# A change to a kernel

A Trainium2 kernel in Tile for eight cores. Each change is traced through the code before it is run; then its result is given, and at the end why.

## The inputs

From the reference program:

~~~python
D_MODEL = 1024
BATCH = 1
SEQ = 512
DEPTH = 2
GRID_W = 64
NA_HEADS = 8
NA_HEAD_DIM = 64
NA_WIN_ROWS = 8
NA_WIN_COLS = 16
NA_WIDTH = NA_HEADS * NA_HEAD_DIM
MLA_HEADS = 8
MLA_Q_RANK = 384
MLA_KV_RANK = 256
MLA_NOPE_DIM = 64
MLA_ROPE_DIM = 32
MLA_V_DIM = 64
MLA_WIDTH = MLA_HEADS * MLA_V_DIM
ROPE_BASE = 10000.0
Q_BLOCK = 128
N_EXPERTS = 16
EC_CAPACITY = 2
EXPERT_FF = 1024
PLE_DIM = 256
RMS_EPS = 1e-6
IN_SPLITS = [NA_WIDTH, NA_WIDTH, NA_WIDTH, MLA_Q_RANK, MLA_KV_RANK, MLA_ROPE_DIM, D_MODEL, D_MODEL]
IN_COLS = sum(IN_SPLITS)
IN_CUTS = [int(c) for c in np.cumsum(IN_SPLITS)[:-1]]
kernel_name = "hybrid_na_mla_ec_moe_encoder"
_drawn_inputs = setup_float32
def setup_float32(seed: int = 0) -> dict:
    key = jax.random.key(0)
    ks = jax.random.split(key, 24)
    def nrm(k, shape, scale):
        return jax.random.normal(k, shape, jnp.float32) * scale
    def gain(k, shape):
        return 1.0 + 0.01 * jax.random.normal(k, shape, jnp.float32)
    L, D = DEPTH, D_MODEL
    return {
        "x": nrm(ks[0], (BATCH, SEQ, D), 1.0),
        "p": nrm(ks[1], (DEPTH, BATCH, SEQ, PLE_DIM), 1.0),
        "norm_mix": gain(ks[2], (L, D)),
        "w_in": nrm(ks[3], (L, D, IN_COLS), D ** -0.5),
        "na_rpb": nrm(ks[4], (L, NA_HEADS, 2 * NA_WIN_ROWS - 1, 2 * NA_WIN_COLS - 1), 0.02),
        "mla_q_norm": gain(ks[5], (L, MLA_Q_RANK)),
        "mla_wq_up": nrm(ks[6], (L, MLA_Q_RANK, MLA_HEADS * (MLA_NOPE_DIM + MLA_ROPE_DIM)), MLA_Q_RANK ** -0.5),
        "mla_kv_norm": gain(ks[7], (L, MLA_KV_RANK)),
        "mla_wkv_up": nrm(ks[8], (L, MLA_KV_RANK, MLA_HEADS * (MLA_NOPE_DIM + MLA_V_DIM)), MLA_KV_RANK ** -0.5),
        "w_na_o": nrm(ks[9], (L, NA_WIDTH, D), NA_WIDTH ** -0.5),
        "w_mla_o": nrm(ks[10], (L, MLA_WIDTH, D), MLA_WIDTH ** -0.5),
        "w_out": nrm(ks[11], (L, D, D), D ** -0.5),
        "norm_moe": gain(ks[12], (L, D)),
        "w_router": nrm(ks[13], (L, D, N_EXPERTS), D ** -0.5),
        "moe_w1": nrm(ks[14], (L, N_EXPERTS, D, EXPERT_FF), D ** -0.5),
        "moe_w3": nrm(ks[15], (L, N_EXPERTS, D, EXPERT_FF), D ** -0.5),
        "moe_w2": nrm(ks[16], (L, N_EXPERTS, EXPERT_FF, D), EXPERT_FF ** -0.5),
        "norm_ple": gain(ks[17], (L, D)),
        "ple_gate_w": nrm(ks[18], (L, D, D), D ** -0.5),
        "ple_w": nrm(ks[19], (L, PLE_DIM, D), PLE_DIM ** -0.5),
        "norm_final": gain(ks[20], (D,)),
    }
def setup_float32(seed=0):
    import zlib
    import numpy as np
    out = dict(_drawn_inputs(seed))
    spreads = {}
    factors = {'norm_mix': 8.0,
     'na_rpb': 8.0,
     'mla_q_norm': 8.0,
     'mla_kv_norm': 8.0,
     'norm_moe': 4.176,
     'norm_ple': 185.445,
     'norm_final': 200.0}
    for name, (base, spread) in spreads.items():
        noise = np.random.default_rng([zlib.crc32(name.encode()), seed]).standard_normal(out[name].shape)
        drawn = base * np.exp(spread * noise) if base else spread * noise
        out[name] = __import__('jax').numpy.asarray(drawn.astype(out[name].dtype))
    for name, factor in factors.items():
        out[name] = (out[name] * factor).astype(out[name].dtype)
    return out
def setup_inputs():
    return {k: jnp.asarray(v).astype(jnp.bfloat16) for k, v in setup_float32(0).items()}
~~~

## The kernel

This version passes the check below. Parts that the changes do not touch are left out, as marked.

~~~python
import numpy as np
import ml_dtypes
import concourse.bass as bass
from concourse import mybir
BF = mybir.dt.bfloat16
F16 = mybir.dt.float16
F32 = mybir.dt.float32
A = mybir.AluOpType
AF = mybir.ActivationFunctionType
AX = mybir.AxisListType
CORES = ("core_a", "core_b", "hbm")
# ... lines 12 to 19 stand in the diff
        "x": (None, CORES, None),
        "p": (None, None, CORES, None),
        "na_rpb": (None, CORES, None, None),
# ... lines 23 to 28 left out
BLK_START = [0, 8, 24, 32]
KIND_OF_BLK = [0, 1, 1, 2]
KIND_DELTA = [0, -8, -16]
def _tables():
    t = {}
    t["ident"] = np.eye(128, dtype=np.float32)
    misc = np.zeros((128, 128), np.float32)
# ... lines 36 to 46 stand in the diff
        for qc in range(16):
            col = 16 * j + qc
# ... lines 49 to 77 left out
def kernel(tc, ins, outs):
    nc = tc.nc
    tabs = _tables()
    dram = {k: nc.inline_tensor(v, name="tab_" + k) for k, v in tabs.items()}
    pid = nc.sync.partition_id()
    rpb_pad = nc.dram_tensor("rpb_pad", [2, 15, 64], BF, kind="Internal")
    out = outs[0]
    with tc.sbuf_pool(name="const", bufs=1) as cp, tc.sbuf_pool(name="wts", bufs=1) as wp, \
            tc.sbuf_pool(name="work", bufs=1) as sp, tc.psum_pool(name="ps", bufs=8) as pp, \
            tc.manual_schedule(engines={E.PE, E.Activation, E.DVE, E.Pool, E.SP}):
        def psum():
            return pp.tile([128, 512], F32, name="bank", tag="bank")
        def t2(name, shape=(128, 8, 64), dt=F32):
            return sp.tile(list(shape), dt, name=name, tag="t2", bufs=NT2)
        ident = cp.tile([128, 128], F32, name="ident")
        identb = cp.tile([128, 128], BF, name="identb")
        identh = cp.tile([128, 128], F16, name="identh")
        misc = cp.tile([128, 128], F32, name="misc")
        thr = cp.tile([128, 15, 64], BF, name="thr")
        rope = cp.tile([128, 2, 64], F32, name="rope")
# ... lines 98 to 105 stand in the diff
        mhalf = cp.tile([64, 2], F32, name="mhalf")
        wrout = cp.tile([128, 2, 8, 16], BF, name="wrout")
        rpbs = cp.tile([15, 2, 64], BF, name="rpbs")
        bias_t = [cp.tile([128, 3, 256], BF, name=f"bias{i}") for i in range(2)]
# ... lines 110 to 122 left out
        def gated(d):
            if gate_ins[0] is not None:
                tc.add_manual_dep(d.ins, gate_ins[0], mybir.DependencyInfo(mybir.DependencyClass.Sync, mybir.DependencyReason.DATA), reason="pace")
        def wchunk(name, src, tag="w", bufs=NW, shape=(128, 8, 512)):
            t = wp.tile(list(shape), BF, name=name, tag=tag, bufs=bufs)
            gated(nc.sync.dma_start(out=t[:], in_=src))
            return t
# ... lines 130 to 148 stand in the diff
        def load_out(l):
            wo = kp(ins["w_out"][l])
            W[l]["out"] = [wchunk(f"wout{l}_{i}", wo[:, :, 512 * i:512 * i + 512]) for i in range(2)]
        def load_moe(l, e, names):
            d = W[l].setdefault(f"moe{e}", {})
            for n in names:
                src = kp(ins["moe_" + n][l, e])
                d[n] = [wchunk(f"{n}_{l}_{e}_{i}", src[:, :, 512 * i:512 * i + 512]) for i in range(2)]
        def load_ple(l):
            src = kp(ins["ple_gate_w"][l])
# ... lines 159 to 186 stand in the diff
        nc.vector.memset(bones[:], 0.0)
        nc.vector.memset(bones[0:64, 0:64], 1.0)
# ... lines 189 to 196 left out
        def split(src, shape, name, lo=True, scale=None):
            hi = sp.tile(shape, F16, name=name + "_hi", tag=name + "_hi")
            if scale is None:
                nc.scalar.copy(hi[:], src)
            else:
                nc.scalar.mul(hi[:], src, scale)
            if not lo:
                return [hi]
            lw = sp.tile(shape, F16, name=name + "_lo", tag=name + "_lo")
            if scale is None:
                nc.vector.tensor_sub(lw[:], src, hi[:])
            else:
                nc.vector.scalar_tensor_tensor(out=lw[:], in0=src, scalar=scale, in1=hi[:], op0=A.mult, op1=A.subtract)
            return [hi, lw]
        def col_rstd(reds, eps, name, between=None):
# ... lines 212 to 231 left out
        def rms_apply(xt, gain, lo=True, f32=False):
            sq, xg, h = t2("sq"), t2("xg"), t2("h")
            for v in HV:
                nc.scalar.activation(sq[:, v], xt[:, v], AF.Square)
            nc.gpsimd.tensor_tensor(out=xg[:], in0=xt[:], in1=gain.unsqueeze(2).to_broadcast([128, 8, 64]), op=A.mult)
            rs = col_rstd([[sq[:, k, :] for k in range(8)]], 1024.0 * EPS, "n")
            for v in HV:
                nc.vector.tensor_tensor(out=h[:, v], in0=xg[:, v], in1=rs.unsqueeze(1).to_broadcast([128, 4, 64]), op=A.mult)
            if f32:
                return h
            hi = sp.tile([128, 8, 64], F16, name="h_hi", tag="h_hi")
            for v in HV:
                nc.scalar.copy(hi[:, v], h[:, v])
            if not lo:
                return [hi]
            lw = sp.tile([128, 8, 64], F16, name="h_lo", tag="h_lo")
            for v in HV:
                nc.vector.tensor_sub(lw[:, v], h[:, v], hi[:, v])
            return [hi, lw]
        def accum(ps, pairs):
            n = len(pairs)
            for i, (lt, rt) in enumerate(pairs):
# ... lines 254 to 267 stand in the diff
            nc.tensor.transpose(psx[:, k, :], x_tok[:, k * 128:(k + 1) * 128], identb[0:64, 0:64])
        nc.vector.tensor_copy(xt[:], psx[:])
        psg = pp.tile([128, 66], BF, name="psg", tag="bank")
# ... lines 271 to 274 left out
        def gain(i, l):
            return g32[:, 16 * i + 8 * l:16 * i + 8 * l + 8]
# ... lines 277 to 281 left out
        def prep_qr(l):
            w = W[l]
            w["qr"] = sp.tile([128, 3, 8, 32], BF, name=f"wqr{l}", tag="wqr")
            qv = w["qup"][:].rearrange("p k (h c) -> p k h c", h=8)
            for s in range(2):
                for g in range(2):
                    o = 64 + 16 * g + 8 * (1 - s)
                    nc.gpsimd.tensor_copy(w["qr"][:, :, :, 16 * g + 8 * s:16 * g + 8 * s + 8], qv[:, :, :, o:o + 8])
        pT = cp.tile([128, 2, 2, 64], BF, name="pT")
        def late_setup():
            psp = pp.tile([128, 2, 2, 64], BF, name="psp", tag="bank")
            for l in range(2):
# ... lines 294 to 428 stand in the diff
                pt = t2("P", (128, 512), PD)
                den = sp.tile([128, 1], F32, name="den", tag="den", bufs=6)
                nc.scalar.activation(pt[:, 0:n], ps[:, 0:n], AF.Exp, bias=nm[:], scale=1.0, accum_out=den[:])
# ... lines 432 to 448 left out
            def att_PV(i):
                ps_ov = psum()
                if i < 4:
                    accum(ps_ov[:, 0:64], [(PT_t[i][:, c * 128:c * 128 + 128], vn[:, 2 * i + c, :]) for c in range(2)])
                else:
# ... lines 454 to 468 stand in the diff
                res = [hi]
                for b in range(2):
                    nc.scalar.copy(hi[64 * b:64 * b + 64], rv[64 * b:64 * b + 64, :, b, :])
# ... lines 472 to 479 left out
                att_S(i)
            ps_vn, ps_vm = psum(), psum()
# ... lines 482 to 511 stand in the diff
            ps_y = psum()
            for half in range(2):
# ... lines 514 to 526 stand in the diff
                    nc.vector.scalar_tensor_tensor(out=ms[1][:, c], in0=mg[:, c], scalar=0.5, in1=ms[0][:, c], op0=A.mult, op1=A.subtract)
            x1 = sp.tile([128, 8, 64], F32, name="x1", tag="xt", bufs=2)
            ps_x = [psum(), psum()]
            for kh in range(2):
                for m in range(8):
                    c0 = (m % 4) * 128
# ... lines 533 to 546 left out
            re = sp.tile([128, 16], F32, name="re", tag="re")
            rsum = sp.tile([128, 1], F32, name="rsum", tag="rsum")
# ... lines 549 to 557 stand in the diff
                for k in range(4):
                    for b in (0, 64):
                        nc.tensor.matmul(ps[b:b + 64, k * 128:k * 128 + 128], h2s[q][:, k + b // 16, :], identh[:], start=True, stop=True)
                ps_h.append(ps)
            nc.scalar.copy(send_h[:, 0, :], ps_h[0][:])
            ac = sp.tile([128, 8, 1], F32, name="ac", tag="ac")
            nc.vector.tensor_scalar(out=ac[0:64, :, 0], in0=re[0:64, 0:16:2], scalar1=rr[0:64], scalar2=None, op0=A.mult)
# ... lines 565 to 584 stand in the diff
            ps_b = psum()
            nc.tensor.matmul(ps_b[:], bones[:], dg[:].rearrange("p a b -> p (a b)"), start=True, stop=True)
            warm(2)
            rowb = ps_b[:].rearrange("p (a b) -> p a b", a=8)
            rank = sp.tile([128, 8], F32, name="rank", tag="rank")
            junk = sp.tile([128, 8, 64], BF, name="junk", tag="junk")
# ... lines 591 to 615 stand in the diff
            nc.vector.tensor_copy(xs[0][:, 4:8, :], pg_[1])
            if nh > 1:
# ... lines 618 to 628 left out
            for e in range(2):
# ... lines 630 to 632 left out
                for n in ("w1", "w3"):
                    for m in range(8):
                        ps = pb["w1"] if n == "w1" else ps3[m // 4]
                        c0 = (m % 4) * 128
# ... lines 637 to 643 stand in the diff
                    nc.vector.scalar_tensor_tensor(out=th[:, c], in0=th[:, c], scalar=1.0, in1=pb["w1"][:, c], op0=A.add, op1=A.mult)
                for half in range(2):
                    c = slice(256 * half, 256 * half + 256)
# ... lines 647 to 653 left out
            for part in range(2):
                for n in range(2):
                    for i, (k, q) in enumerate(ksteps[part]):
                        for e in range(2):
                            nc.tensor.matmul(ps_z[n][64 * e:64 * e + 64, :], gs[e][q][:, k * 64:k * 64 + 64], w[f"moe{e}"]["w2"][n][:, k, :],
# ... lines 659 to 665 stand in the diff
                nc.scalar.activation(ys[0][:, c], ps_z[n][:], AF.Copy, scale=val[:])
                if nh > 1:
                    nc.vector.scalar_tensor_tensor(out=ys[1][:, c], in0=ps_z[n][:], scalar=val[:], in1=ys[0][:, c], op0=A.mult, op1=A.subtract)
            for i in range(2):
                for m in range(4 * i, 4 * i + 4):
# ... lines 671 to 673 left out
                    if two:
                        nc.scalar.copy(s4[i][:, :, 0, m % 4, :], pv)
                        nc.vector.tensor_tensor(out=s4[i][:, :, 1, m % 4, :], in0=pv, in1=s4[i][:, :, 0, m % 4, :], op=A.subtract)
                    elif m % 2:
# ... lines 678 to 694 stand in the diff
            warm(6)
            for i in range(2):
                ps = psum()
# ... lines 698 to 705 left out
            for half in range(2):
                c = slice(256 * half, 256 * half + 256)
                ps_pg = psum()
                for m in range(4):
                    accum(ps_pg[:, m * 64:m * 64 + 64], [(w["pg"][half][:, k, m * 128:m * 128 + 128], t[:, k, :]) for t in h3s for k in range(8)])
                nc.scalar.activation(tp[:, c], ps_pg[:, 0:256], AF.Tanh, scale=0.5)
# ... lines 712 to 717 stand in the diff
            nc.gpsimd.tensor_tensor(out=xg[:, v], in0=xt[:, v], in1=g32[:, 48:56][:, v].unsqueeze(2).to_broadcast([128, 4, 64]), op=A.mult)
        ps = psum()
# ... lines 720 to 725 left out
        fin = t2("fin", (64, 1024), BF)
        pst = []
        for n in range(2):
            ps = psum()
            for k in range(4):
                nc.tensor.transpose(ps[0:64, k * 128:k * 128 + 128], xg[:, 4 * n + k, :], ident[:])
# ... lines 732 to 742 stand in the diff
~~~

## The check

Each version is built for the chip and then run in the instruction-level simulator with its race detector on. The run must end, and the outputs must be finite and agree with the reference within bounds. A version can fail by a data race, a semaphore race, a deadlock, NaN or inf, wrong values, a read of memory that it has not written, or a refusal by the build. The simulator fills memory that was never written with NaN and refuses most reads of bytes that still belong to an earlier tile. Tile gives a tile its slot at its first write; tiles of one tag take their slots in the order in which the code first writes them, while other ready work may be reordered; a deadlock over slots is found when the kernel is built.

## Change 1, to the kernel above

~~~diff
--- before.py
+++ after.py
@@ -12,8 +12,8 @@
 GROUP = [list(range(8))]
 NEG = -30000.0
 EPS = 1e-6
-NT2 = 15
-NW = 10
+NT2 = 18
+NW = 8
 E = mybir.EngineType
 def input_shard_spec():
     return {
@@ -36,11 +36,6 @@
     misc[:, 0:64] = np.arange(64)[None, :]
     misc[:, 64:128] = (np.arange(64)[None, :] < (np.arange(128) % 64)[:, None]).astype(np.float32)
     t["misc"] = misc
-    tiny = -1.2e-38
-    thr = np.zeros((128, 15 * 64), np.float32)
-    thr[:, 0:448] = tiny
-    thr[:, 448:512] = misc[:, 64:128] * tiny
-    t["thr"] = thr.astype(ml_dtypes.bfloat16)
     t["identb"] = np.eye(128, dtype=np.float32).astype(ml_dtypes.bfloat16)
     mask = np.zeros((128, 3, 8, 32), np.float32)
     for kind, j in ((0, 0), (1, 1), (2, 3)):
@@ -98,8 +93,8 @@
         ones = cp.tile([128, 128], F32, name="ones")
         bones = cp.tile([128, 128], F32, name="bones")
         id2 = cp.tile([128, 64], BF, name="id2")
-        x_tok = cp.tile([64, 1024], BF, name="x_tok")
-        p_tok = cp.tile([64, 2, 256], BF, name="p_tok")
+        x_tok = t2("x_tok", (64, 1024), BF)
+        p_tok = t2("p_tok", (64, 2, 256), BF)
         grow = cp.tile([66, 128], BF, name="grow")
         g32 = cp.tile([128, 66], F32, name="g32")
         eps2 = cp.tile([64, 2], F32, name="eps2")
@@ -130,19 +125,24 @@
         W = [{}, {}]
         def kp(ap):
             return ap.rearrange("(k p) c -> p k c", p=128)
-        def load_pre(l):
+        def load_lat(l):
             w = W[l]
             win = kp(ins["w_in"][l])
             w["lat"] = wp.tile([128, 8, 704], BF, name=f"wlat{l}", tag="wlat", bufs=1)
             gated(nc.sync.dma_start(out=w["lat"][:, :, 0:672], in_=win[:, :, 1536:2208]))
-            w["q"] = wchunk(f"wq{l}", win[:, :, 0:512])
-            w["v"] = wchunk(f"wv{l}", win[:, :, 1024:1536])
+        def load_up(l):
+            w = W[l]
             w["qup"] = wchunk(f"wqup{l}", kp(ins["mla_wq_up"][l]), tag="wqup", bufs=1, shape=(128, 3, 768))
             w["kvup"] = wchunk(f"wkvup{l}", kp(ins["mla_wkv_up"][l]), tag="wkvup", bufs=1, shape=(128, 2, 1024))
-            w["k"] = wchunk(f"wk{l}", win[:, :, 512:1024])
-        def load_gates(l, g0, g1):
+        def load_heads(l):
+            w = W[l]
             win = kp(ins["w_in"][l])
-            W[l].setdefault("gate", []).extend(wchunk(f"wg{l}_{i}", win[:, :, 2208 + 512 * i:2720 + 512 * i]) for i in range(g0, g1))
+            w["nq"] = wp.tile([128, 8, 192], BF, name=f"wnq{l}", tag="wnq", bufs=1)
+            for i, o in enumerate((0, 1024, 512)):
+                gated(nc.sync.dma_start(out=w["nq"][:, :, 64 * i:64 * i + 64], in_=win[:, :, bass.ds(pid * 64 + o, 64)]))
+            w["g"] = wp.tile([128, 8, 256], BF, name=f"wg{l}", tag="wg", bufs=1)
+            for i in range(2):
+                gated(nc.sync.dma_start(out=w["g"][:, :, 128 * i:128 * i + 128], in_=win[:, :, bass.ds(pid * 128 + 2208 + 1024 * i, 128)]))
         def load_o(l):
             W[l]["oa"] = wchunk(f"woa{l}", kp(ins["w_na_o"][l]), shape=(128, 4, 1024))
             W[l]["ob"] = wchunk(f"wob{l}", kp(ins["w_mla_o"][l]), shape=(128, 4, 1024))
@@ -159,28 +159,31 @@
             W[l]["pw"] = wchunk(f"pw{l}", kp(ins["ple_w"][l]), tag="pw", bufs=1, shape=(128, 2, 1024))
             W[l]["pg"] = [wchunk(f"pg{l}_{i}", src[:, :, 512 * i:512 * i + 512]) for i in range(2)]
         nc.vector.memset(rpbs[:], 0.0)
-        load_pre(0)
+        nc.scalar.dma_start(out=rpbs[:, :, 16:47], in_=ins["na_rpb"][:, 0, :, :].rearrange("l a b -> a l b"))
+        load_lat(0)
+        load_up(0)
+        load_heads(0)
         for b in range(0, 128, 32):
             nc.sync.dma_start(out=rope[b:b + 32, :, :], in_=dram["rope"][bass.ds(pid, 1), :, :, :].rearrange("o d t c -> (o d) t c"))
-        nc.sync.dma_start(out=rpbs[:, :, 16:47], in_=ins["na_rpb"][:, 0, :, :].rearrange("l a b -> a l b"))
-        mask = sp.tile([128, 3, 256], BF, name="mask", tag="e8", bufs=4)
-        onehot = sp.tile([120, 2, 8, 128], BF, name="onehot", tag="e8", bufs=4)
-        nc.sync.dma_start(out=mask[:], in_=dram["mask"][:, :].rearrange("p (a b) -> p a b", a=3))
-        nc.sync.dma_start(out=onehot[:], in_=dram["onehot"][:, :].rearrange("p (a b c) -> p a b c", a=2, b=8))
-        nc.sync.dma_start(out=rpb_pad[:, :, :].rearrange("l a b -> a l b"), in_=rpbs[:])
-        load_gates(0, 0, 2)
         gts = []
-        for l in range(2):
-            gt = sp.tile([120, 2, 48], BF, name="gt", tag="gt", bufs=2)
+        mask = t2("mask", (128, 3, 256), BF)
+        onehot = [t2(f"onehot{i}", (120, 8, 128), BF) for i in range(2)]
+        def load_consts():
+            nc.sync.dma_start(out=rpb_pad[:, :, :].rearrange("l a b -> a l b"), in_=rpbs[:])
+            gated(nc.sync.dma_start(out=mask[:], in_=dram["mask"][:, :].rearrange("p (a b) -> p a b", a=3)))
             for ch in range(2):
-                src = bass.AP(rpb_pad[:, :, :].tensor, l * 960 + ch * 8, [[64, 15], [1, 8], [1, 48]])
-                nc.sync.dma_start(out=gt[:, ch, :], in_=src)
-            gts.append(gt)
-        nc.sync.dma_start(out=misc[:], in_=dram["misc"][:, :])
-        nc.sync.dma_start(out=thr[:].rearrange("p a b -> p (a b)"), in_=dram["thr"][:, :])
-        for l in range(2):
-            nc.sync.dma_start(out=p_tok[:, l, :], in_=ins["p"][l, 0, :, :])
-            nc.sync.dma_start(out=wrout[:, l], in_=ins["w_router"][l].rearrange("(k p) e -> p k e", p=128))
+                gated(nc.sync.dma_start(out=onehot[ch][:], in_=dram["onehot"][:, 1024 * ch:1024 * ch + 1024].rearrange("p (b c) -> p b c", b=8)))
+            for l in range(2):
+                gt = sp.tile([120, 2, 48], BF, name="gt", tag="gt", bufs=2)
+                for ch in range(2):
+                    src = bass.AP(rpb_pad[:, :, :].tensor, l * 960 + ch * 8, [[64, 15], [1, 8], [1, 48]])
+                    nc.sync.dma_start(out=gt[:, ch, :], in_=src)
+                gts.append(gt)
+            for l in range(2):
+                gated(nc.sync.dma_start(out=p_tok[:, l, :], in_=ins["p"][l, 0, :, :]))
+            gated(nc.sync.dma_start(out=misc[:], in_=dram["misc"][:, :]))
+            for l in range(2):
+                gated(nc.sync.dma_start(out=wrout[:, l], in_=ins["w_router"][l].rearrange("(k p) e -> p k e", p=128)))
         nc.vector.memset(mhalf[:], -0.5)
         nc.vector.memset(eps2[:, 0:1], 384.0 * EPS)
         nc.vector.memset(eps2[:, 1:2], 256.0 * EPS)
@@ -254,14 +257,11 @@
                 nc.tensor.matmul(ps, lt, rt, start=(i == 0), stop=(i == n - 1))
         def mark():
             gate_ins[0] = nc.gpsimd.memset(gatew[0:1, 0:1], 0.0).ins.name
-        def exchange(items, gate=False):
-            with tc.collective(replica_groups=GROUP, shared_outs=[d for d, _, _, _ in items], sems=len(items)) as cc:
-                for (d, s_, pat, kind), sem in zip(items, cc.sems):
-                    cc.remote_dma_broadcast_einops(d, s_, remote_sem=sem, **{kind: pat})
-                if gate:
-                    mark()
-                for (d, s_, pat, kind), sem in zip(items, cc.sems):
-                    cc.wait_inc(sem, 16, acquire=[d])
+        def coll(outs):
+            cm = tc.collective(replica_groups=GROUP, shared_outs=outs, sems=len(outs))
+            return cm, cm.__enter__()
+        def close(cm):
+            cm.__exit__(None, None, None)
         xt = sp.tile([128, 8, 64], F32, name="xt0", tag="xt", bufs=2)
         psx = pp.tile([128, 8, 64], BF, name="psx", tag="bank")
         for k in range(8):
@@ -294,135 +294,141 @@
                 for k in range(2):
                     nc.tensor.transpose(psp[:, l, k, :], p_tok[:, l, k * 128:(k + 1) * 128], identb[0:64, 0:64])
             nc.vector.tensor_copy(pT[:], psp[:])
+            nc.vector.memset(thr[:, 0:7, :], -1.2e-38)
+            nc.vector.tensor_scalar(out=thr[:, 7, :], in0=misc[:, 64:128], scalar1=-1.2e-38, scalar2=None, op0=A.mult)
+            nc.vector.memset(thr[:, 8:15, :], 0.0)
             for l in range(2):
                 for kind in range(3):
                     ps = psum()
                     o = 16 + KIND_DELTA[kind]
                     for kr in range(8):
-                        accum(ps[:, kr * 32:kr * 32 + 32], [(onehot[:, ch, kr, :], gts[l][:, ch, o:o + 32]) for ch in range(2)])
+                        accum(ps[:, kr * 32:kr * 32 + 32], [(onehot[ch][:, kr, :], gts[l][:, ch, o:o + 32]) for ch in range(2)])
                     nc.vector.tensor_add(bias_t[l][:, kind, :], ps[:, 0:256], mask[:, kind, :])
         nc.vector.tensor_add(id2[:], identb[:, 0:64], identb[:, 64:128])
         v8 = lambda ap: ap.rearrange("p (h t) -> p h t", h=8)
-        def gate_mm(l, hs, chunks):
-            for ch in chunks:
-                g, m = ch // 8, ch % 8
-                if m == 0:
-                    tgs[g] = (psum(), t2(f"tg{g}", (128, 512)))
-                ps, t = tgs[g]
-                c0 = (m % 4) * 128
-                accum(ps[:, m * 64:m * 64 + 64], [(W[l]["gate"][2 * g + m // 4][:, k, c0:c0 + 128], t_[:, k, :]) for t_ in hs for k in range(8)])
-                if m % 4 == 3:
-                    c = slice(64 * (m - 3), 64 * m + 64)
-                    nc.scalar.activation(t[:, c], ps[:, c], AF.Tanh, scale=0.5)
         for l in range(2):
             w = W[l]
             two = l == 0
+            hall = [sp.tile([128, 8, 8, 64], F16, name=f"hall{q}", tag="e8", bufs=4) for q in range(2)]
+            recv = sp.tile([128, 2, 8, 64], F32, name="recv", tag="e4", bufs=3)
+            cm, cc = coll([hall[0][:], hall[1][:], recv[:]])
+            hs = rms_apply(xt, gain(0, l))
+            for q in range(2):
+                cc.remote_dma_broadcast_einops(hall[q][:].rearrange("p r k t -> p r (k t)"), hs[q][:].rearrange("p k t -> p (k t)"), remote_sem=cc.sems[q], repeat="R p f -> S p R f")
+            mark()
             if l == 0:
-                hs = rms_apply(xt, gain(0, l))
+                load_consts()
                 prep_kr(0)
             else:
-                hs = rms_apply(xt, gain(0, l))
-            tgs = [None, None]
+                load_moe(1, 0, ("w1",))
             def proj(ps, wt, c0, c1):
                 accum(ps, [(wt[:, k, c0:c1], t[:, k, :]) for t in hs for k in range(8)])
-            send = sp.tile([128, 8, 4, 64], F32, name="send", tag="e8", bufs=4)
-            sv = send[:].rearrange("p (i b) f t -> p i b f t", b=2)
-            nc.gpsimd.memset(send[96:128, :, 2:4, :], 0.0)
+            send = sp.tile([128, 8, 2, 64], F32, name="send", tag="e4", bufs=3)
             ps_lat = psum()
             for m in range(5):
                 proj(ps_lat[:, m * 64:m * 64 + 64], w["lat"], m * 128, m * 128 + 128)
-            lsq = sp.tile([128, 5, 64], F32, name="lsq", tag="lsq")
+            ps_kr = psum()
+            proj(ps_kr[64:128, 0:64], w["lat"], 640, 704)
+            lsq = t2("lsq", (128, 5, 64))
             nc.scalar.activation(lsq[:].rearrange("p a b -> p (a b)"), ps_lat[:, 0:320], AF.Square)
-            lx = sp.tile([128, 5, 64], F32, name="lx", tag="lx")
+            lx = t2("lx", (128, 5, 64))
             for a, b, o in ((0, 3, 56 + 3 * l), (3, 5, 62 + 2 * l)):
                 nc.vector.tensor_tensor(out=lx[:, a:b], in0=ps_lat[:, a * 64:b * 64].rearrange("p (a b) -> p a b", a=b - a),
                                         in1=g32[:, o:o + b - a].unsqueeze(2).to_broadcast([128, b - a, 64]), op=A.mult)
-            v4 = lambda ap: ap.rearrange("p (h t) -> p h t", h=4)
-            def pairs(n):
-                ps = psum()
-                for i in range(4):
-                    proj(ps[:, i * 64:i * 64 + 64], w[n], i * 128, i * 128 + 128)
-                return ps
-            ps_q = pairs("q")
-            def mid():
-                ps_v = pairs("v")
-                for b in range(2):
-                    nc.scalar.copy(sv[64:128, :, b, 0, :], v4(ps_v[64 * b:64 * b + 64, 0:256]))
-                ps_kr = psum()
-                proj(ps_kr[64:128, 0:64], w["lat"], 640, 704)
-                return ps_kr
-            for b in range(2):
-                nc.scalar.copy(sv[0:64, :, b, 0, :], v4(ps_q[64 * b:64 * b + 64, 0:256]))
-            hold = []
-            if l == 0:
-                prep_qr(0)
-            lrs = col_rstd([[lsq[:, k, :] for k in range(3)], [lsq[:, k, :] for k in range(3, 5)]], eps2[:], "l", between=lambda: hold.append(mid()))
-            ps_kr = hold[0]
-            lh = sp.tile([128, 5, 64], F32, name="lh", tag="lh")
-            nc.vector.tensor_tensor(out=lh[:, 0:3], in0=lx[:, 0:3], in1=lrs[:, 0:64].unsqueeze(1).to_broadcast([128, 3, 64]), op=A.mult)
-            nc.vector.tensor_tensor(out=lh[:, 3:5], in0=lx[:, 3:5], in1=lrs[:, 64:128].unsqueeze(1).to_broadcast([128, 2, 64]), op=A.mult)
-            ls = split(lh[:], [128, 5, 64], "lat")
             C, Sn = rope[:, 0:1, :], rope[:, 1:2, :]
             kt = sp.tile([128, 2, 64], F32, name="kt", tag="kt")
             for b, (o, cs_) in enumerate(((64, C), (96, Sn))):
                 nc.vector.tensor_tensor(out=kt[64:96, b], in0=ps_kr[o:o + 32, 0:64], in1=cs_[o:o + 32, 0, :], op=A.mult)
-            nc.gpsimd.tensor_tensor(out=send[64:96, :, 3, :], in0=kt[64:96, 0:1, :].to_broadcast([32, 8, 64]),
+            ps_qv, ps_k = psum(), psum()
+            def qv(q):
+                for k in range(8):
+                    nc.tensor.matmul(ps_qv[:], w["nq"][:, k, 0:128], hall[q][:, :, k, :], start=(q == 0 and k == 0), stop=(q == 1 and k == 7))
+            def mid():
+                if l == 0:
+                    prep_qr(0)
+                for q in range(2):
+                    cc.wait_inc(cc.sems[q], 16, acquire=[hall[q][:]])
+                qv(0)
+            lrs = col_rstd([[lsq[:, k, :] for k in range(3)], [lsq[:, k, :] for k in range(3, 5)]], eps2[:], "l", between=mid)
+            nc.gpsimd.tensor_tensor(out=send[64:96, :, 1, :], in0=kt[64:96, 0:1, :].to_broadcast([32, 8, 64]),
                                     in1=kt[64:96, 1:2, :].to_broadcast([32, 8, 64]), op=A.add)
-            ps_k = pairs("k")
+            lh = t2("lh", (128, 5, 64))
+            nc.vector.tensor_tensor(out=lh[:, 0:3], in0=lx[:, 0:3], in1=lrs[:, 0:64].unsqueeze(1).to_broadcast([128, 3, 64]), op=A.mult)
+            nc.vector.tensor_tensor(out=lh[:, 3:5], in0=lx[:, 3:5], in1=lrs[:, 64:128].unsqueeze(1).to_broadcast([128, 2, 64]), op=A.mult)
+            ls = split(lh[:], [128, 5, 64], "lat")
             ps_mq, ps_qr, ps_kv = psum(), psum(), psum()
-            for hh in range(8):
-                accum(ps_mq[0:96, hh * 64:hh * 64 + 64], [(w["qup"][:, k, hh * 96:hh * 96 + 96], t[:, k, :]) for t in ls for k in range(3)])
             for g in range(2):
                 accum(ps_qr[:, g * 64:g * 64 + 64], [(w["qr"][:, k, 4 * g:4 * g + 4, :].rearrange("p a b -> p (a b)"), t[:, k, :]) for t in ls for k in range(3)])
             for hh in range(8):
+                accum(ps_mq[0:96, hh * 64:hh * 64 + 64], [(w["qup"][:, k, hh * 96:hh * 96 + 96], t[:, k, :]) for t in ls for k in range(3)])
+            for hh in range(8):
                 accum(ps_kv[:, hh * 64:hh * 64 + 64], [(w["kvup"][:, k, hh * 128:hh * 128 + 128], t[:, 3 + k, :]) for t in ls for k in range(2)])
-            for b in range(2):
-                nc.scalar.copy(sv[0:64, :, b, 1, :], v4(ps_k[64 * b:64 * b + 64, 0:256]))
             rt = [t2(f"rt{i}") for i in range(2)]
-            nc.vector.tensor_tensor(out=rt[0][64:96], in0=v8(ps_mq[64:96, :]), in1=C[64:96].to_broadcast([32, 8, 64]), op=A.mult)
-            nc.scalar.copy(send[0:64, :, 2, :], v8(ps_mq[0:64, :]))
             for j in range(4):
                 nc.vector.tensor_tensor(out=rt[1][64:96].rearrange("p (g j) t -> p j g t", j=4)[:, j], in0=ps_qr[32 * j:32 * j + 32, 0:128].rearrange("p (g t) -> p g t", g=2),
                                         in1=Sn[32 * j:32 * j + 32].to_broadcast([32, 2, 64]), op=A.mult)
-            nc.gpsimd.tensor_tensor(out=send[64:96, :, 2, :], in0=rt[0][64:96], in1=rt[1][64:96], op=A.add)
-            nc.scalar.copy(send[0:64, :, 3, :], v8(ps_kv[0:64, :]))
-            nc.vector.tensor_copy(send[64:128, :, 1, :], v8(ps_kv[64:128, :]))
-            recv = sp.tile([128, 4, 8, 64], F32, name="recv", tag="e8", bufs=4)
-            exchange([(recv[:], send[:], "R p S f c -> S p f R c", "rearrange")], gate=True)
+            nc.vector.tensor_tensor(out=rt[0][64:96], in0=v8(ps_mq[64:96, :]), in1=C[64:96].to_broadcast([32, 8, 64]), op=A.mult)
+            nc.scalar.copy(send[0:64, :, 0, :], v8(ps_mq[0:64, :]))
+            nc.vector.tensor_tensor(out=send[64:96, :, 0, :], in0=rt[0][64:96], in1=rt[1][64:96], op=A.add)
+            nc.scalar.copy(send[0:64, :, 1, :], v8(ps_kv[0:64, :]))
+            nc.vector.tensor_copy(send[96:128, :, 0, :], v8(ps_kv[64:96, :]))
+            nc.scalar.copy(send[96:128, :, 1, :], v8(ps_kv[96:128, :]))
+            cc.remote_dma_broadcast_einops(recv[:], send[:], remote_sem=cc.sems[2], rearrange="R p S f c -> S p f R c")
+            mark()
+            cc.wait_inc(cc.sems[2], 16, acquire=[recv[:]])
+            close(cm)
             if l == 0:
-                load_gates(0, 2, 4)
                 load_o(0)
                 load_out(0)
-                late_setup()
-                gate_mm(0, hs, range(4))
+                load_moe(0, 0, ("w1",))
             else:
                 load_moe(1, 0, ("w3",))
                 load_moe(1, 1, ("w1",))
-                gate_mm(1, hs, range(8))
+            qv(1)
+            for k in range(8):
+                for q in range(2):
+                    nc.tensor.matmul(ps_k[64 * q:64 * q + 64, :], w["nq"][:, k, 128:192], hall[q][:, :, k, :], start=(k == 0), stop=(k == 7))
+            if l == 0:
+                late_setup()
             qn = t2("qn", (64, 4, 8, 16))
             qm = t2("qm", (96, 4, 8, 16))
             vb = [t2(f"vb{i}", (128, 2, 8, 32)) for i in range(2)]
-            nc.vector.tensor_scalar(out=qn[:], in0=recv[0:64, 0, :, :].rearrange("p r (j c) -> p j r c", j=4), scalar1=0.125, scalar2=None, op0=A.mult)
-            nc.scalar.mul(qm[:], recv[0:96, 2, :, :].rearrange("p r (j c) -> p j r c", j=4), float(96.0 ** -0.5))
+            kl, kn = t2("kl", (64, 512)), t2("kn", (64, 8, 64))
+            nc.vector.tensor_scalar(out=qn[:], in0=ps_qv[0:64, :].rearrange("p (r j c) -> p j r c", r=8, j=4), scalar1=0.125, scalar2=None, op0=A.mult)
             for j in range(4):
-                cpy = nc.gpsimd.tensor_copy if j % 2 else nc.vector.tensor_copy
-                cpy(vb[j // 2][64:128, j % 2], recv[64:128, 0, :, BLK_START[j]:BLK_START[j] + 32])
+                cpy = nc.scalar.copy if j % 2 else nc.vector.tensor_copy
+                cpy(vb[j // 2][64:128, j % 2], ps_qv[64:128, :].rearrange("p (r c) -> p r c", r=8)[:, :, BLK_START[j]:BLK_START[j] + 32])
+            nc.scalar.copy(kl[:], ps_k[64:128, :])
+            nc.vector.tensor_add(kn[:].rearrange("p r c -> p (r c)"), ps_k[0:64, :], kl[:])
+            nc.scalar.mul(qm[:], recv[0:96, 0, :, :].rearrange("p r (j c) -> p j r c", j=4), float(96.0 ** -0.5))
             PD = F32 if two else F16
             idp = ident if two else identh
             vn = t2("vn", (128, 8, 64), PD)
             vm = sp.tile([128, 4, 64], PD, name="vm", tag="vm")
-            vmsrc = recv[64:128, 1, :, :].rearrange("p r c -> p (r c)")
             osa = t2("osa", (128, 4, 2, 64))
             osbm = t2("osbm", (128, 4, 2, 64))
+            r2 = {"a": t2("recv2a"), "b": t2("recv2b")}
+            tsend = sp.tile([128, 8, 2, 64], F32, name="tsend", tag="e4", bufs=3)
+            trecv = sp.tile([128, 2, 8, 64], F32, name="trecv", tag="e4", bufs=3)
+            cm, cc = coll([r2["a"][:], r2["b"][:], trecv[:]])
+            ps_gate = {}
+            def gate_mm(steps):
+                for st in steps:
+                    g, q, k = st // 16, (st // 8) % 2, st % 8
+                    if st % 16 == 0:
+                        ps_gate[g] = psum()
+                    nc.tensor.matmul(ps_gate[g][:], w["g"][:, k, 128 * g:128 * g + 128], hall[q][:, :, k, :], start=(st % 16 == 0), stop=(st % 16 == 15))
+                    if st % 16 == 15:
+                        nc.scalar.activation(tsend[:, :, g, :], v8(ps_gate[g][:]), AF.Tanh, scale=0.5)
             S_ps, P_t, R_d, PT_t = {}, {}, {}, {}
             def att_S(i):
                 ps = psum()
                 S_ps[i] = ps
                 if i < 4:
-                    nc.tensor.matmul(ps[:, 0:256], qn[:, i].rearrange("p a b -> p (a b)"), recv[0:64, 1, :, BLK_START[i]:BLK_START[i] + 32], start=True, stop=False)
+                    nc.tensor.matmul(ps[:, 0:256], qn[:, i].rearrange("p a b -> p (a b)"), kn[:, :, BLK_START[i]:BLK_START[i] + 32], start=True, stop=False)
                     nc.tensor.matmul(ps[:, 0:256], identb[:], bias_t[l][:, KIND_OF_BLK[i], :], start=False, stop=True)
                 else:
-                    nc.tensor.matmul(ps[:], qm[:, i - 4].rearrange("p a b -> p (a b)"), recv[0:96, 3, :, :].rearrange("p r c -> p (r c)"), start=True, stop=True)
+                    nc.tensor.matmul(ps[:], qm[:, i - 4].rearrange("p a b -> p (a b)"), recv[0:96, 1, :, :].rearrange("p r c -> p (r c)"), start=True, stop=True)
                 n = 256 if i < 4 else 512
                 nm = sp.tile([128, 1], F32, name="nm", tag="nm", bufs=6)
                 nc.vector.tensor_reduce(out=nm[:], in_=ps[:, 0:n], op=A.max, axis=AX.X, negate=True)
@@ -454,15 +460,14 @@
                     accum(ps_ov[:, 0:64], [(PT_t[i][:, c * 128:c * 128 + 128], vm[:, c, :]) for c in range(4)])
                 dst = osa[:, i] if i < 4 else osbm[:, i - 4]
                 nc.vector.tensor_scalar(out=dst, in0=ps_ov[:, 0:64].unsqueeze(1).to_broadcast([128, 2, 64]), scalar1=R_d[i][0][:], scalar2=None, op0=A.mult)
-            s2, r2, osp = {}, {}, {}
+            s2, osp = {}, {}
             def att_out(n, src):
                 ps_ot = psum()
                 for j in range(4):
                     nc.tensor.transpose(ps_ot[:, j * 128:j * 128 + 128], src[:, j].rearrange("p a b -> p (a b)"), ident[:])
                 s2[n] = t2("send2" + n)
                 nc.vector.tensor_copy(s2[n][:].rearrange("p r (j c) -> p r j c", j=4), ps_ot[:].rearrange("p (j r c) -> p r j c", j=4, r=8))
-                r2[n] = t2("recv2" + n)
-                exchange([(r2[n][:], s2[n][:], "R p S c -> S p R c", "rearrange")], gate=(n == "b"))
+                cc.remote_dma_broadcast_einops(r2[n][:], s2[n][:], remote_sem=cc.sems["ab".index(n)], rearrange="R p S c -> S p R c")
             def o_split(n):
                 hi = sp.tile([128, 4, 64], F16, name=f"o{n}_hi", tag=f"o{n}_hi")
                 rv = r2[n][:].rearrange("p (a b) c -> p a b c", b=2)
@@ -482,30 +487,36 @@
             for j in range(8):
                 nc.tensor.transpose(ps_vn[:, j * 64:j * 64 + 64], vb[j // 4][64:128, (j // 2) % 2, 4 * (j % 2):4 * (j % 2) + 4, :].rearrange("p a b -> p (a b)"), ident[64:128, 64:128])
             for j in range(4):
-                nc.tensor.transpose(ps_vm[:, j * 64:j * 64 + 64], vmsrc[:, j * 128:j * 128 + 128], ident[64:128, 64:128])
+                for f in range(2):
+                    nc.tensor.transpose(ps_vm[:, j * 64 + 32 * f:j * 64 + 32 * f + 32], recv[96:128, f, 2 * j:2 * j + 2, :].rearrange("p r c -> p (r c)"), ident[96:128, 96:128])
             nc.vector.tensor_copy(vn[:].rearrange("p a b -> p (a b)"), ps_vn[:])
             nc.vector.tensor_copy(vm[:].rearrange("p a b -> p (a b)"), ps_vm[:, 0:256])
             for i in range(8):
                 att_T(i)
                 if i + 4 < 8:
                     att_S(i + 4)
-                if i >= 4:
-                    c0 = (4 if two else 8) + 2 * (i - 4)
-                    gate_mm(l, hs, range(c0, c0 + 2))
+                gate_mm(range(6 * i, min(6 * i + 6, 32)))
                 if i:
                     att_PV(i - 1)
                 if i == 5:
                     att_out("a", osa)
+                    cc.remote_dma_broadcast_einops(trecv[:], tsend[:], remote_sem=cc.sems[2], rearrange="R p S g c -> S p g R c")
             att_PV(7)
             att_out("b", osbm)
+            mark()
+            for i, t in ((0, r2["a"]), (2, trecv), (1, r2["b"])):
+                cc.wait_inc(cc.sems[i], 16, acquire=[t[:]])
+            close(cm)
+            nh = 2 if two else 1
+            rec_h = [sp.tile([128, 8, 512], F16, name=f"rec_h{q}", tag="e8", bufs=4) for q in range(nh)]
+            rec_c = sp.tile([128, 8, 1], F32, name="rec_c", tag="rec_c")
+            cm, cc = coll([rec_c[:]] + [t[:] for t in rec_h])
             if l == 0:
-                load_moe(0, 0, ("w1", "w3"))
+                load_moe(0, 0, ("w3",))
                 load_moe(0, 1, ("w1",))
             else:
                 load_moe(1, 1, ("w3",))
             osp["a"] = o_split("a")
-            if two:
-                gate_mm(0, hs, range(12, 16))
             def y_mm(n, ps, half):
                 for m in range(4 * half, 4 * half + 4):
                     accum(ps[:, m * 64:m * 64 + 64], [(w["o" + n][:, k, m * 128:m * 128 + 128], t[:, k, :]) for t in osp[n] for k in range(4)])
@@ -514,13 +525,13 @@
                 y_mm("a", ps_y, half)
             ma, mb, mg = t2("ma", (128, 512)), t2("mb", (128, 512)), t2("mg", (128, 512))
             osp["b"] = o_split("b")
-            nc.vector.scalar_tensor_tensor(out=ma[:], in0=tgs[0][1][:], scalar=1.0, in1=ps_y[:], op0=A.add, op1=A.mult)
+            nc.vector.scalar_tensor_tensor(out=ma[:], in0=trecv[:, 0].rearrange("p r c -> p (r c)"), scalar=1.0, in1=ps_y[:], op0=A.add, op1=A.mult)
             ms = [sp.tile([128, 512], F16, name=f"m_{q}", tag=f"m_{q}") for q in range(2 if two else 1)]
             ps_y = [psum(), psum()]
             for half in range(2):
                 c = slice(256 * half, 256 * half + 256)
                 y_mm("b", ps_y[half], half)
-                nc.vector.scalar_tensor_tensor(out=mb[:, c], in0=tgs[1][1][:, c], scalar=1.0, in1=ps_y[half][:, c], op0=A.add, op1=A.mult)
+                nc.vector.scalar_tensor_tensor(out=mb[:, c], in0=trecv[:, 1].rearrange("p r c -> p (r c)")[:, c], scalar=1.0, in1=ps_y[half][:, c], op0=A.add, op1=A.mult)
                 nc.vector.tensor_add(mg[:, c], ma[:, c], mb[:, c])
                 nc.scalar.mul(ms[0][:, c], mg[:, c], 0.5)
                 if two:
@@ -549,9 +560,7 @@
             nc.scalar.activation(re[:], ps_r[:, 0:16], AF.Exp, bias=rm[:], scale=1.0, accum_out=rsum[:])
             rr = sp.tile([128, 1], F32, name="rr", tag="rr")
             nc.vector.reciprocal(rr[:], rsum[:])
-            nh = 2 if two else 1
             send_h = t2("send_h", (128, 2, 512), F16)
-            rec_h = [sp.tile([128, 8, 512], F16, name=f"rec_h{q}", tag="e8", bufs=4) for q in range(nh)]
             ps_h = []
             for q in range(nh):
                 ps = psum()
@@ -565,20 +574,29 @@
             nc.vector.tensor_scalar(out=ac[64:128, :, 0], in0=re[64:128, 1:16:2], scalar1=rr[64:128], scalar2=None, op0=A.mult)
             if two:
                 nc.vector.tensor_copy(send_h[:, 1, :], ps_h[1][:])
-            rec_c = sp.tile([128, 8, 1], F32, name="rec_c", tag="rec_c")
-            exchange([(rec_c[:], ac[:], "R p S c -> S p R c", "rearrange")] +
-                     [(rec_h[q][:], send_h[:, q, :], "R p f -> S p R f", "repeat") for q in range(nh)], gate=True)
+            cc.remote_dma_broadcast_einops(rec_c[:], ac[:], remote_sem=cc.sems[0], rearrange="R p S c -> S p R c")
+            for q in range(nh):
+                cc.remote_dma_broadcast_einops(rec_h[q][:], send_h[:, q, :], remote_sem=cc.sems[1 + q], repeat="R p f -> S p R f")
+            mark()
+            cc.wait_inc(cc.sems[0], 16, acquire=[rec_c[:]])
+            for q in range(nh):
+                cc.wait_inc(cc.sems[1 + q], 16, acquire=[rec_h[q][:]])
+            close(cm)
             if l == 0:
                 load_moe(0, 1, ("w3",))
                 load_moe(0, 0, ("w2",))
                 load_moe(0, 1, ("w2",))
                 load_ple(0)
-                load_pre(1)
+                load_lat(1)
+                load_up(1)
+                load_heads(1)
             else:
                 load_moe(1, 0, ("w2",))
                 load_moe(1, 1, ("w2",))
                 load_ple(1)
             warm(6)
+            r4 = [sp.tile([128, 8, nh, 4, 64], F16, name=f"r4{i}", tag="e8", bufs=4) for i in range(2)]
+            cm, cc = coll([t[:] for t in r4])
             colv = rec_c[:, :, 0]
             dg = t2("dg")
             nc.vector.tensor_tensor(out=dg[:], in0=id2[:].unsqueeze(1).to_broadcast([128, 8, 64]), in1=colv.unsqueeze(2).to_broadcast([128, 8, 64]), op=A.mult)
@@ -591,25 +609,32 @@
             disp = t2("disp", (128, 8, 2, 64), F16)
             ps_g = [psum(), psum()]
             rk = sp.tile([128, 4, 2, 2], F32, name="rk", tag="rk")
-            for g in range(4):
-                for r in (2 * g, 2 * g + 1):
-                    nc.vector.scalar_tensor_tensor(out=junk[:], in0=rowb, scalar=rec_c[:, r, :], in1=thr[:, 7 - r:15 - r, :],
-                                                   op0=A.subtract, op1=A.is_gt, accum_out=rank[:, r:r + 1])
-                ps_rk = psum()
-                for e in range(2):
-                    sel = ident[:, 64 * e:64 * e + 64]
-                    for b in (0, 64):
-                        nc.tensor.matmul(ps_rk[b:b + 64, 2 * e:2 * e + 2], sel, rank[:, 2 * g:2 * g + 2], start=True, stop=True)
-                nc.scalar.copy(rk[:, g].rearrange("p a b -> p (a b)"), ps_rk[:, 0:4])
+            def disp_e(g, e):
                 for r in range(2):
-                    for e in range(2):
-                        nc.gpsimd.tensor_scalar(out=disp[:, 2 * g + r, e, :], in0=misc[:, 0:64], scalar1=rk[:, g, e, r:r + 1], scalar2=None, op0=A.is_equal)
+                    eng = nc.vector if e else nc.gpsimd
+                    eng.tensor_scalar(out=disp[:, 2 * g + r, e, :], in0=misc[:, 0:64], scalar1=rk[:, g, e, r:r + 1], scalar2=None, op0=A.is_equal)
+            def gather(g):
                 for r in (2 * g, 2 * g + 1):
                     for q in range(nh):
                         for k in range(4):
                             for b in (0, 64):
                                 nc.tensor.matmul(ps_g[b // 64][:, k * 128:k * 128 + 128], rec_h[q][b:b + 64, r, k * 128:k * 128 + 128],
                                                  disp[b:b + 64, r].rearrange("p a b -> p (a b)"), start=(r == 0 and q == 0 and k == 0), stop=(r == 7 and q == nh - 1 and k == 3))
+            for g in range(5):
+                if g < 4:
+                    for r in (2 * g, 2 * g + 1):
+                        nc.vector.scalar_tensor_tensor(out=junk[:], in0=rowb, scalar=rec_c[:, r, :], in1=thr[:, 7 - r:15 - r, :],
+                                                       op0=A.subtract, op1=A.is_gt, accum_out=rank[:, r:r + 1])
+                    ps_rk = psum()
+                    for e in range(2):
+                        sel = ident[:, 64 * e:64 * e + 64]
+                        for b in (0, 64):
+                            nc.tensor.matmul(ps_rk[b:b + 64, 2 * e:2 * e + 2], sel, rank[:, 2 * g:2 * g + 2], start=True, stop=True)
+                    nc.scalar.copy(rk[:, g].rearrange("p a b -> p (a b)"), ps_rk[:, 0:4])
+                    disp_e(g, 0)
+                if g:
+                    disp_e(g - 1, 1)
+                    gather(g - 1)
             xs = [t2(f"xs{q}", (128, 8, 128), F16) for q in range(nh)]
             pg_ = [ps_g[hb][:].rearrange("p (k s) -> p k s", k=4) for hb in range(2)]
             nc.scalar.copy(xs[0][:, 0:4, :], pg_[0])
@@ -637,7 +662,7 @@
                         accum(ps[:, m * 64:m * 64 + 64], [(w[f"moe{e}"][n][m // 4][:, k, c0:c0 + 128], t[:, k, 64 * e:64 * e + 64]) for t in xs for k in range(8)])
                 th = t2("th", (128, 512))
                 gg = t2("gg", (128, 512))
-                gq = [sp.tile([128, 512], F16, name=f"g{e}_{q}", tag=f"g{e}_{q}") for q in range(nh)]
+                gq = [sp.tile([128, 512], F16, name=f"g{e}_{q}", tag=(("h_hi", "h_lo"), ("m_0", "m_1"))[e][q]) for q in range(nh)]
                 for half in range(2):
                     c = slice(256 * half, 256 * half + 256)
                     nc.scalar.activation(th[:, c], pb["w1"][:, c], AF.Tanh, scale=0.5)
@@ -659,7 +684,6 @@
                                              start=(part == 0 and i == 0), stop=(part == 1 and i == len(ksteps[1]) - 1))
             ys = [t2(f"ys{q}", (128, 1024), F16) for q in range(nh)]
             s4 = [sp.tile([128, 8, nh, 4, 64], F16, name=f"s4{i}", tag="e8", bufs=4) for i in range(2)]
-            r4 = [sp.tile([128, 8, nh, 4, 64], F16, name=f"r4{i}", tag="e8", bufs=4) for i in range(2)]
             x2 = sp.tile([128, 8, 64], F32, name="x2", tag="xt", bufs=2)
             for n in range(2):
                 c = slice(512 * n, 512 * n + 512)
@@ -678,17 +702,15 @@
                         nc.scalar.copy(s4[i][:, :, 0, m % 4, :], pv)
                     else:
                         nc.vector.tensor_copy(s4[i][:, :, 0, m % 4, :], pv)
-            with tc.collective(replica_groups=GROUP, shared_outs=[t[:] for t in r4], sems=2) as cc:
-                for i in range(2):
-                    cc.remote_dma_broadcast_einops(r4[i][:], s4[i][:], remote_sem=cc.sems[i], rearrange="R p S h m c -> S p R h m c")
-                mark()
-                for i in range(2):
-                    cc.wait_inc(cc.sems[i], 16, acquire=[r4[i][:]])
+            for i in range(2):
+                cc.remote_dma_broadcast_einops(r4[i][:], s4[i][:], remote_sem=cc.sems[i], rearrange="R p S h m c -> S p R h m c")
+            mark()
+            for i in range(2):
+                cc.wait_inc(cc.sems[i], 16, acquire=[r4[i][:]])
+            close(cm)
             if l == 0:
-                load_gates(1, 0, 4)
                 load_o(1)
                 load_out(1)
-                load_moe(1, 0, ("w1",))
             ps_pw = psum()
             for m in range(8):
                 accum(ps_pw[:, m * 64:m * 64 + 64], [(w["pw"][:, k, m * 128:m * 128 + 128], pT[:, l, k, :]) for k in range(2)])
@@ -712,6 +734,8 @@
                 nc.vector.scalar_tensor_tensor(out=tp[:, c], in0=tp[:, c], scalar=1.0, in1=ps_pw[:, c], op0=A.add, op1=A.mult)
                 nc.vector.scalar_tensor_tensor(out=x3[:, HV[half]].rearrange("p a b -> p (a b)"), in0=tp[:, c], scalar=0.5, in1=x2[:, HV[half]].rearrange("p a b -> p (a b)"), op0=A.mult, op1=A.add)
             xt = x3
+        every = [sp.tile([64, 8, 512], BF, name=f"every{n}", tag="e8", bufs=4) for n in range(2)]
+        cm, cc = coll([t[:] for t in every])
         sq, xg = t2("sq"), t2("xg")
         for v in HV:
             nc.scalar.activation(sq[:, v], xt[:, v], AF.Square)
@@ -732,11 +756,10 @@
             pst.append(ps)
         nc.scalar.activation(fin[:, 0:512], pst[0][0:64, :], AF.Copy, scale=rsd[:])
         nc.vector.tensor_scalar(out=fin[:, 512:1024], in0=pst[1][0:64, :], scalar1=rsd[:], scalar2=None, op0=A.mult)
-        every = [sp.tile([64, 8, 512], BF, name=f"every{n}", tag="e8", bufs=4) for n in range(2)]
-        with tc.collective(replica_groups=GROUP, shared_outs=[t[:] for t in every], sems=2) as cc:
-            for n in range(2):
-                cc.remote_dma_broadcast_einops(every[n][:], fin[:, 512 * n:512 * n + 512], remote_sem=cc.sems[n], repeat="R p f -> S p R f")
-            for n in range(2):
-                cc.wait_inc(cc.sems[n], 16, acquire=[every[n][:]])
+        for n in range(2):
+            cc.remote_dma_broadcast_einops(every[n][:], fin[:, 512 * n:512 * n + 512], remote_sem=cc.sems[n], repeat="R p f -> S p R f")
+        for n in range(2):
+            cc.wait_inc(cc.sems[n], 16, acquire=[every[n][:]])
+        close(cm)
         for n in range(2):
             nc.sync.dma_start(out=out[0, :, 512 * n:512 * n + 512].rearrange("(r c) f -> c r f", c=64), in_=every[n][:])
~~~

### Trace

1. Hunks in order:
   - NT2 15→18, NW 10→8.
   - The `thr` table is dropped. `x_tok` and `p_tok` move to tag t2.
   - `load_pre`/`load_gates` become `load_lat`/`load_up`/`load_heads`, with new tiles `wnq` [128,8,192] and `wg` [128,8,256].
   - The rpb load moves to the Scalar queue. `mask` and `onehot` become t2 tiles, loaded inside `load_consts`.
   - `exchange` becomes `coll`/`close`.
   - `thr` is built in `late_setup`.
   - Normalised activations are broadcast into `hall`. Q, K and V of one head, and one 128-channel gate slice, are computed per core.
   - `send`/`recv` shrink to two fields, tag e4. Gates return through `tsend`/`trecv`.
   - `rec_h`, `r4` and `every` are declared at earlier collective entries.
   - The dispatch loop is software-pipelined. `gq` borrows tags h_hi/h_lo and m_0/m_1.

2. Space per partition.
   - Added: t2 +6144, wnq +3072, wg +4096, e4 3×4096 = +12288; total +25600.
   - Removed: w −16384, x_tok −2048, p_tok −1024, lsq/lx/lh −3840, four g tags −4096; total −27392.
   - The net is −1792 bytes. New t2 tenants include onehot 8×128×2 = 2048, x_tok 2048, mask 1536. None exceeds the 2048-byte slot.

3. Do the head weights hold the right columns? `enumerate((0, 1024, 512))` puts q at 0:64, v at 64:128, k at 128:192, each from `pid * 64 + o`. `qv` uses 0:128, so ps_qv rows 0:64 are q and 64:128 are v. `w["nq"][:, k, 128:192]` is k. Gates start at 2208, width 1024 each, and slice `pid * 128` is one of eight chunks. The columns agree.

4. `hall[q]` is [p, r, k, t], 8×8×64×2 = 8192 bytes, filled through `repeat="R p f -> S p R f"` with f = (k t). The moving operand `hall[q][:, :, k, :]` is [128,8,64] = 512 columns, one bank. `mid` waits sems 0 and 1 with acquire before `qv(0)`, so the first read follows the wait.

5. Accumulation in ps_qv: start at q=0,k=0, stop at q=1,k=7. Between `qv(0)` and `qv(1)` come lh matmuls into other banks. By the Trainium skill's PSUM page, a first_mm clears only its own bank × written quadrants, so the open group survives. ps_k interleaves two groups, q=0 on partitions 0:64 and q=1 on 64:128: different quadrants, each with its own start. `kl` takes 64:128 down to 0:64, and `kn` adds ps_k[0:64] and kl. The add has one PSUM input, which is legal.

6. Are all bytes of `send` written now that the memset is gone? Field 0: 0:64 Scalar, 64:96 Vector from rt, 96:128 from ps_kv[64:96]. Field 1: 0:64 Scalar, 64:96 Pool from kt, 96:128 from ps_kv[96:128]. Every row of both fields has a writer. On receipt, `vm` transposes `recv[96:128, f, 2*j:2*j+2]`, [32,128], with a 32×32 identity at 96, into columns 64j+32f. j=0: 0:32 and 32:64; j=3: 192:224 and 224:256. The V dimensions come back in order. Base 96 with K=32 is a listed row tile.

7. The `qm` rows 0:96 of field 0 and the key rows 0:96 of field 1 hold nope and rope halves in matching order. `rt` inputs both start at 64, same quadrant, so the Vector add has no mismatched quadrants.

8. Gate trips: i=0 steps 0..5; i=2 steps 12..17, where step 15 closes g=0 and writes tsend[:, :, 0]; i=5 steps 30,31, where 31 closes g=1. The `trecv` broadcast stands after that, still at i=5. Ranges 36 and 42 are empty. `trecv` [p,g,R,c] has R = sender = channel chunk m, so flattening gives m*64+c, the layout of ps_y. Both halves are complete.

9. e4, three slots: recv, send, then trecv at the collective entry, and tsend at i=2 as the fourth. Could tsend block? `send` is finished once its remote DMA has read it, and that precedes; nothing of send depends on tsend. recv's last reader is att_S(7) at i=3. Layer 1 repeats this with free slots.

10. e8, four slots: hall×2, rec_h×2 (layer 0), r4×2, s4×2. r4 needs hall released; the last hall read is gate step 31, well before the r4 entry. s4 needs rec_h released, after `gather(3)` at g=4. Layer 1: hall×2, rec_h×1, r4×2, s4×2, every×2, each following released tiles. No holder waits on its successor.

11. Tag w, eight slots, layer 0: oa, ob, out×2, e0w1×2, e0w3×2. e1w1 waits for oa/ob, read by y_mm; e1w3 waits for out; e0w2 for e0w1; e1w2 for e0w3; pg for e1w1. Layer 1: oa/ob, out and e0w1 follow e1w3, e0w2 and e1w2; then e0w3 follows pg, and e1w1 waits for oa/ob of layer 1. Nothing behind a waiting SP load is needed by the matmuls it waits for: W[l]["out"] and the first expert weights are ahead of it. No cycle.

12. PSUM and t2 in attention. The prologue has qn, qm, vb×2, kn, r2×2 and four P: about 11 of 18, kl gone after kn. vn replaces vb; PT, osa, osbm and send2 follow as P, qn and kn leave. A gate bank is held beside score banks, whose readers do not depend on later matmuls; its own 16 steps finish by i=2. The omitted att_T lines decide the exact peak, but no printed line exceeds it.

13. Semaphores: each collective has one semaphore per output, one broadcast on each, one wait of 16 each. Order 0,2,1 in the second is harmless since the three are distinct. Each `close` precedes the next `coll`, so none nest. Shared outputs are named at entry, before any peer sends, and earlier tenants of those in e4 and e8 are covered by steps 9 and 10.

14. `thr`: rows 0:7 tiny, row 7 mask×tiny, 8:15 zero, the old table. 1.2e-38 is above the smallest normal. `misc` is loaded in `load_consts`, before `late_setup`. `gts` is filled there too. rpb_pad is written before the gt loads, as DMAs with a DRAM dependency on the named tensor. p_tok and mask are written before their reads.

15. Dispatch pipeline: g=0 writes ranks and disp e=0; g=1 adds `disp_e(0, 1)` then `gather(0)`; g=4 only `disp_e(3, 1)` and `gather(3)`. Both e halves are written before each gather. ps_g start at r=0 and stop at r=7 keep their order.

16. gq tags: h_hi's old tenant h2s was last read for ps_h; m_0/m_1 were last read at the ps_x projection. The next h_hi write is after the ps_z matmuls. Each is 1024 bytes and fits. Where prep_kr/prep_qr of layer 1 are called is left out; their keys `lat`, `qup` still exist.

17. Weighing: no fault is established. The riskiest new access is the PE read of `hall` filled by peers, closed by `cc.wait_inc(cc.sems[q], 16, acquire=[hall[q][:]])` before `qv(0)`. Residual risk lies in long-open collectives and slot order in unseen lines. The forecast is that the version passes.

Verdict before the run: it passes the check (chance of passing: 77 in 100).

### Result

The version passed the check.

## Why change 1 passed

A near version deadlocked:

~~~text
concourse.bass_interp.DeadlockException: Deadlock detected!
Tile send_244 (needed by I-381, InstTensorTensor from kernel.py::352) is waiting for a slot of tag 'e4' of pool 'work' (bufs=3); all of that tag's slots are held by mask_160, onehot_161, recv_191.
Tile bank_598 (needed by I-599, InstMatmult from kernel.py::256) is waiting for a slot of tag 'bank' (without tag= or offset=, a tile's tag is its name) of pool 'ps' (bufs=8); all of that tag's slots are held by bank_351, bank_352, bank_389, bank_391, bank_544, bank_562, bank_580, psp_535.
If the tiles on a line above must be live at the same time, raise bufs= for their tag or give some of them another tag.
[cut]
~~~

From that version to this one:

~~~diff
--- before.py
+++ after.py
@@ -167,10 +167,11 @@
             nc.sync.dma_start(out=rope[b:b + 32, :, :], in_=dram["rope"][bass.ds(pid, 1), :, :, :].rearrange("o d t c -> (o d) t c"))
         gts = []
-        mask = sp.tile([128, 3, 256], BF, name="mask", tag="e4", bufs=3)
-        onehot = sp.tile([120, 2, 8, 128], BF, name="onehot", tag="e4", bufs=3)
+        mask = t2("mask", (128, 3, 256), BF)
+        onehot = [t2(f"onehot{i}", (120, 8, 128), BF) for i in range(2)]
         def load_consts():
             nc.sync.dma_start(out=rpb_pad[:, :, :].rearrange("l a b -> a l b"), in_=rpbs[:])
             gated(nc.sync.dma_start(out=mask[:], in_=dram["mask"][:, :].rearrange("p (a b) -> p a b", a=3)))
-            gated(nc.sync.dma_start(out=onehot[:], in_=dram["onehot"][:, :].rearrange("p (a b c) -> p a b c", a=2, b=8)))
+            for ch in range(2):
+                gated(nc.sync.dma_start(out=onehot[ch][:], in_=dram["onehot"][:, 1024 * ch:1024 * ch + 1024].rearrange("p (b c) -> p b c", b=8)))
             for l in range(2):
                 gt = sp.tile([120, 2, 48], BF, name="gt", tag="gt", bufs=2)
@@ -302,5 +303,5 @@
                     o = 16 + KIND_DELTA[kind]
                     for kr in range(8):
-                        accum(ps[:, kr * 32:kr * 32 + 32], [(onehot[:, ch, kr, :], gts[l][:, ch, o:o + 32]) for ch in range(2)])
+                        accum(ps[:, kr * 32:kr * 32 + 32], [(onehot[ch][:, kr, :], gts[l][:, ch, o:o + 32]) for ch in range(2)])
                     nc.vector.tensor_add(bias_t[l][:, kind, :], ps[:, 0:256], mask[:, kind, :])
         nc.vector.tensor_add(id2[:], identb[:, 0:64], identb[:, 64:128])
~~~

The place most likely to break was slot tenure at the start of layer 0. `mask` and `onehot` are written in `load_consts()` but read only in `late_setup()`, which stands after the send of `send`.

The rule comes from the message: a tile's first write needs a free slot of its tag. In the near version tag e4 had bufs=3, all "held by mask_160, onehot_161, recv_191". `send_244` therefore could not be written at I-381, an InstTensorTensor, likely the Pool add into `send[64:96, :, 1, :]`. `late_setup()` could not release `mask` and `onehot` either. I-599 (likely one of its matmuls) lacked a bank, with all eight held, `psp_535` among them. Likely the copies that would free those banks stood behind the blocked write to `send`.

This version uses `mask = t2("mask", (128, 3, 256), BF)` and two `onehot` tiles of 2048 bytes, which fit t2 slots. Only `recv` and `send` then occupy e4 at that point. Printed t2 tiles up to the send are at most 13 of `NT2 = 18`: x_tok, p_tok, mask, onehot×2, sq, xg, h, lsq, lx, lh, rt×2. Tiles inside left-out lines are not counted.

On a chip. No chip run of this version is shown, and a pass in the simulator leaves that open.

The trace in hindsight. The forecast was right, but the decisive hazard was only half closed. Step 9 counts e4 as `recv`, `send`, `trecv`, `tsend`, and step 2 sees that `onehot` fits 2048 bytes. No step asks how long `mask` and `onehot` stay live, or counts t2 before attention.

Step 4, "`mid` waits sems 0 and 1", is false: `wait_inc` executes nothing there, and `acquire=[hall[q][:]]` makes the later reads wait. Step 17 rests on that acquire, and the read of `hall` is indeed ordered by it; but its riskiest place is not the slot tenure that stopped the near version.

Step 12 leans on the left-out prologue and `att_T` lines, step 16 partly on left-out calls. Step 12's "finish by i=2" is true of the first gate bank only: the second takes steps 16 to 31 and closes at i=5, as step 8 says. The pass settles the slot doubts of steps 9 to 12, at the build, and for the simulator the long-open collectives of step 17.

To carry over. When setup tiles loaded early move into a tag with few slots, list every tile of that tag first written before their last reader, and check that this reader does not itself stand behind one of those writes that finds no free slot.
